# A change to a kernel

A Trainium2 kernel in raw Bass. Each change is traced through the code before it is run; then its result is given, and at the end why.

## The inputs

From the reference program:

~~~python
D_MODEL = 2048
BATCH = 1
SEQ = 256
DEPTH = 2
N_MIXERS = 2
N_RET_LAYERS = (DEPTH + 1) // 2
N_MLA_LAYERS = DEPTH // 2
EPS = 1e-6
ROPE_BASE = 10000.0
BLOCK = 128
RET_HEADS = 8
RET_DK = D_MODEL // RET_HEADS
RET_DV = 2 * RET_DK
RET_WIDTH = RET_HEADS * RET_DV
RET_QK = RET_HEADS * RET_DK
RET_IN = 2 * RET_QK + 2 * RET_WIDTH
MLA_HEADS = 16
MLA_NOPE = 128
MLA_ROPE = 64
MLA_V = 128
MLA_Q_RANK = 512
MLA_KV_RANK = 512
MLA_WIDTH = MLA_HEADS * MLA_V
MLA_IN = MLA_Q_RANK + MLA_KV_RANK + MLA_ROPE + MLA_WIDTH
DEPTH_2 = 1
HEAD_DIM = 64
N_FOX_HEADS = 16
N_DIL_HEADS = 16
FOX_WIDTH = N_FOX_HEADS * HEAD_DIM
DIL_WIDTH = N_DIL_HEADS * HEAD_DIM
MIX_WIDTH = FOX_WIDTH + DIL_WIDTH
ROPE_THETA = 500000.0
ROPE_DIM = HEAD_DIM // 4
DILATED_PAIRS = ((128, 1), (512, 4), (2048, 16))
Q_BLOCK = 128
PEER_HEADS = 8
PEER_N_KEYS = 128
PEER_N_EXPERTS = PEER_N_KEYS * PEER_N_KEYS
PEER_KEY_DIM = 256
PEER_HALF = PEER_KEY_DIM // 2
PEER_TOPK = 16
PEER_TOKEN_BLOCK = 128
def setup_inputs(seed=0):
    out = dict(first_inputs(seed))
    for name, value in second_inputs(seed + 1).items():
        if name != "x":
            out[name + "_2"] = value
    return out
def setup_inputs(seed=0):
    import zlib
    import numpy as np
    out = dict(_drawn_inputs(seed))
    spreads = {}
    factors = {'ada_b': 3.973,
     'ret_gn_g': 4.089,
     'mla_q_norm_g': 8.0,
     'mla_kv_norm_g': 7.938,
     'fox_out_gain_2': 19.013,
     'dil_out_gain_2': 18.431,
     'ffn_norm_gain_2': 34.31,
     'final_norm_gain_2': 7.443}
    for name, (base, spread) in spreads.items():
        noise = np.random.default_rng([zlib.crc32(name.encode()), seed]).standard_normal(out[name].shape)
        drawn = base * np.exp(spread * noise) if base else spread * noise
        out[name] = jnp.asarray(drawn.astype(out[name].dtype))
    for name, factor in factors.items():
        out[name] = (out[name] * factor).astype(out[name].dtype)
    return out
~~~

## The kernel

This version passes the check below. Parts that the changes do not touch are left out, as marked.

~~~python
from contextlib import ExitStack
import numpy as np
import concourse.bass as bass
from concourse import mybir
from concourse.alu_op_type import AluOpType as ALU
F = mybir.dt.float32
FR = mybir.dt.float32r
I32 = mybir.dt.int32
U32 = mybir.dt.uint32
ACT = mybir.ActivationFunctionType
# ... lines 11 to 16 stand in the diff
C2 = 0.0019350051879882812
C3 = 3.0199157663e-07
MAGIC = 12582912.0
PI_IN = 3.1415925
K_ID, K_ONE, K_PM, K_PD, K_TRI = 0, 128, 256, 384, 512
# ... lines 22 to 29 stand in the diff
    pm = np.zeros((128, 128), np.float32)
    pd = np.zeros((128, 128), np.float32)
    for b in (0, 64):
# ... lines 33 to 46 left out
    t[:, K_CM:K_CM + 384] = both(k <= q, np.zeros((256, 256), np.float32))
    count = ((q - k <= 128) & (k <= q)).astype(int) + ((k <= q) & ((q - k) % 4 == 0)) + ((k <= q) & ((q - k) % 16 == 0))
    t[:, K_DM:K_DM + 384] = both(count > 0, np.log(np.maximum(count, 1)).astype(np.float32))
    inv = (500000.0 ** (-np.arange(0, 16, 2) / 16)).astype(np.float32)
    ang = np.arange(256, dtype=np.float32)[None, :] * inv[:, None]
    for b in (0, 8, 64, 72):
        t[b:b + 8, K_DC:K_DC + 256] = np.cos(ang.astype(np.float64))
        t[b:b + 8, K_DS:K_DS + 256] = np.sin(ang.astype(np.float64))
    for b in (16, 80):
        t[b:b + 48, K_DC:K_DC + 256] = 1.0
# ... lines 57 to 62 stand in the diff
    return t, dec.astype(np.float32).reshape(128, 2048)
class Sig:
    def __init__(self, sem, keys, step=1):
        self.sem, self.step, self.made = sem, step, 0
        self.place = {k: i + 1 for i, k in enumerate(keys)}
    def at(self, key):
        return self.sem, self.step * self.place[key]
    def to(self, key):
        self.made += 1
        assert self.place[key] == self.made, (key, self.made)
        return self.sem, self.step
# ... lines 74 to 76 left out
    def to(self):
        self.n += 1
        return self.sem, 1
    def at(self):
        return self.sem, self.n
def flat(x):
    return x.rearrange("p a b -> p (a b)")
def build(nc, A, out):
    ctx = ExitStack()
    with ctx:
        def sem(name):
            return ctx.enter_context(nc.semaphore(name))
        def sig(name, keys, step=1):
            return Sig(sem(name), keys, step)
        def dma_sig(name, keys=("all",)):
            return Sig(sem(name), keys, 16)
# ... lines 93 to 101 left out
        bank = [ps[:, i, :] for i in range(8)]
        def at(off, *shape, of=arena):
            n = int(np.prod(shape))
            (lo_, _), seg = next((k, v) for k, v in of.items() if k[0] <= off and off + n <= k[1])
            a = seg[:, off - lo_:off - lo_ + n]
            if len(shape) == 2:
                a = a.rearrange("p (a b) -> p a b", a=shape[0])
            if len(shape) == 3:
                a = a.rearrange("p (a b c) -> p a b c", a=shape[0], b=shape[1])
            return a
        KB = 256
        X = at(0, 2, D)
        HT = (at(16 * KB, 16, 256, of=arena_r), at(32 * KB, 16, 256, of=arena_r))
        RAWS = 48 * KB
        HLS = 80 * KB
        YG = 112 * KB
        GBA = at(144 * KB, D)
        GBB = at(152 * KB, D)
        W = 160 * KB
# ... lines 121 to 126 left out
        IDN = cst[:, K_ID:K_ID + 128]
# ... lines 128 to 135 left out
        LBO = small[0]
# ... lines 137 to 140 left out
        st = sm(64)
# ... lines 142 to 145 left out
        epsc = sm(1)
        SQ = sm(2, 4)
# ... lines 148 to 174 left out
        RT = [at(144 * KB + 512 + 512 * i, 512) for i in range(2)]
        OS = (at(16 * KB, 16, 256, of=arena_r), at(32 * KB, 16, 256, of=arena_r))
        DM, DC, DS = GBA[:, 0:384], GBA[:, 384:640], GBA[:, 640:896]
        O = at(YG, 2, D)
        FV, DV = at(YG + 4096, 2, 1024), at(YG + 6144, 2, 1024)
        FQ, FK, DQ, DK = (at(W + i * 2048, 8, 256) for i in range(4))
        RAW2 = [at(152 * KB, 512), at(144 * KB + 1408, 512)]
        RT2 = [at(152 * KB + 512 + 512 * i, 512) for i in range(2)]
        LF, LA, LM = (at(152 * KB + 1536 + 32 * i, 2, 16) for i in range(3))
        CTT, NCT = at(144 * KB + 896, 256), at(144 * KB + 1152, 256)
# ... lines 185 to 209 stand in the diff
        def rows(src, k0, nk, c, n):
            return src[k0:k0 + nk * 128, c:c + n].rearrange("(k p) n -> p k n", p=128)
        def unit(src, k0, c, n=512, nk=2):
            return lambda ap: [(ap[:, 0:nk * n].rearrange("p (k n) -> p k n", k=nk), rows(src, k0, nk, c, n))]
        ticks = []
        def addw(fns, n=1024):
            for fn in fns:
                plan.append(("w", n, fn, None))
                if ticks and sum(p[0] == "w" for p in plan) % 9 in (1, 3, 5, 7, 8):
                    plan.append(ticks.pop(0))
        def ada_entry(layer, g, u):
            return ("ada", 1024, unit(A["ada_w"][layer], u * 256, g * 512), (layer, g, u))
        def cols512(src, c, nu=8):
# ... lines 223 to 313 left out
        def acc_of(layer, g):
            j = turn_of(layer, g)
            return [GBB[:, j * 512 + h * 1024:(j + 1) * 512 + h * 1024] for h in range(2)] + [GBA[:, j * 512:(j + 1) * 512]]
        before = {}
# ... lines 318 to 321 left out
        for i, p in enumerate(plan):
            if p[0] == "ada" and p[3][0:2] not in first and p[3][2] == 7:
                nxt = next((w for w, e in enumerate(entry_of) if e > i), NW)
# ... lines 325 to 333 stand in the diff
        ada_v = sig("ada_v", ada_entries)
        ada_g = sig("ada_g", [i for i in ada_entries if plan[i][3][0:2] in first and plan[i][3][2] % 2])
        summed = sig("summed", groups)
# ... lines 337 to 398 left out
        hn_made = sig("hn_made", range(2))
        key_turned, key_copied = sig("key_turned", range(4)), sig("key_copied", range(4))
        query_copied = sig("query_copied", [(g, p) for g in range(4) for p in range(2)])
        quads = [(t, g) for t in range(2) for g in range(4)]
        sel_scored, sel_copied = sig("sel_scored", quads), sig("sel_copied", quads)
        sel_ranked = sig("sel_ranked", [(t, f) for t in range(2) for f in range(2)])
# ... lines 405 to 411 stand in the diff
        def bank_of_pair(x, p):
            return bank[BANK_OF[x, p]]
        def raw_of(w):
# ... lines 415 to 417 left out
            return parts[w % 4][0][:, 0:plan[entry_of[w]][1]]
        def lo_of(w):
            return parts[w % 4][1][:, 0:plan[entry_of[w]][1]]
# ... lines 421 to 428 stand in the diff
            for x, (name, n) in enumerate((("c", 16), ("norm_g", 32), ("attn_norm_gain_2", 16), ("ffn_norm_gain_2", 16),
                                           ("mla_q_norm_g", 4), ("mla_kv_norm_g", 4), ("fox_out_gain_2", 8),
                                           ("dil_out_gain_2", 8))):
                sp.dma_start(ROWA[r0:r0 + n, :], A[name].rearrange("a (n p) -> (a n) p", p=128)).then_inc(*d_rows.to(x))
                r0 += n
            sp.dma_start(ROWB[0:96, :], A["ada_b"].rearrange("a (n p) -> (a n) p", p=128)).then_inc(*d_rows.to(8))
            sp.dma_start(ROWB[96:128, :], A["ret_gn_g"].rearrange("a (n p) -> (a n) p", p=128)).then_inc(*d_rows.to(9))
            for i, (kind, n, fn, info) in enumerate(plan):
                if i >= 8:
                    o = i - 8
                    if plan[o][0] == "w":
                        sp.wait_ge(*lo_made.at(w_of[o]))
                    elif plan[o][0] == "ada":
                        sp.wait_ge(*ada_v.at(o))
                        if o in ada_g.place:
                            sp.wait_ge(*ada_g.at(o))
                    else:
# ... lines 446 to 451 stand in the diff
            sp.wait_ge(*d_out.at(1))
        def gpsimd(g):
            g.dma_start(X, A["x"][0].rearrange("(t p) d -> p t d", p=128)).then_inc(*d_x.to("all"))
            g.dma_start(PI.bitcast(I32), A["positions"][0].partition_broadcast(128)).then_inc(*d_pos.to("all"))
            g.dma_start(flat(DTAB), A["decay"]).then_inc(*d_dec.to("all"))
            g.dma_start(fb, A["forget_bias_2"][0].partition_broadcast(128)).then_inc(*d_fb.to("all"))
            steps = Chain(sem("pool_steps"))
            spare = GBA[:, 1024:1536]
            g.wait_ge(*cact_made.at(0))
            for i in ada_entries:
# ... lines 462 to 467 left out
                if u == 1:
# ... lines 469 to 471 left out
                    g.tensor_scalar(acc, w, cact[:, k:k + 1], None, ALU.mult).then_inc(*ada_g.to(i))
                else:
                    g.wait_ge(*ada_g.at(entry_of_ada[layer, gr, u - 2]))
                    g.wait_ge(*landed[i])
                    g.tensor_scalar(spare, w, cact[:, k:k + 1], None, ALU.mult).then_inc(*steps.to())
                    g.wait_ge(*steps.at())
                    g.tensor_tensor(acc, acc, spare, ALU.add).then_inc(*ada_g.to(i))
            g.wait_ge(*att_out.at(("M", 15)))
            g.wait_ge(*rotated.at(("M", 3)))
            g.dma_start(GBA, A["final_norm_g"].partition_broadcast(128)).then_inc(*d_fg.to("all"))
            g.wait_ge(*fin_scaled.at((3, 1)))
# ... lines 483 to 501 stand in the diff
                if w >= NW:
                    return
# ... lines 504 to 506 left out
                s.copy(hi_of(w), raw_of(w)).then_inc(*hi_made.to(w))
            def turn(x, p, scale, bias, dst):
# ... lines 509 to 524 left out
                s.copy(flat(dst[0][:, 2 * p:2 * p + 2, :]), T).then_inc(*turn_hi.to((x, p)))
            def norm(x, col):
                s.activation(st[:, col:col + 2], st[:, col:col + 2], ACT.Sqrt, bias=epsc).then_inc(*root.to(x))
                s.wait_ge(*rstd.at(x))
                for n in range(4):
                    sl = slice(n * 512, (n + 1) * 512)
                    s.activation(XN[:, 1, sl], X[:, 1, sl], ACT.Copy, scale=st[:, col + 1:col + 2]).then_inc(*scaled_a.to((x, n)))
            def project_out(x, w0, units):
                for n in range(4):
                    for u in range(units):
                        cast(w0 + n * units + u + 4)
                    for t in range(2):
# ... lines 537 to 539 left out
                        s.activation(SQJ[t], X[:, t, n * 512:(n + 1) * 512], ACT.Square, scale=float(D) ** -0.5,
                                     accum_out=SQ[:, t, n:n + 1]).then_inc(*out_sq.to((x, n, t)))
            def gate_copy(y, g):
                s.wait_ge(*gate_sum.at((y, g)))
                s.copy((GBA, GBB)[y][:, g * 512:(g + 1) * 512], bank[7]).then_inc(*gate_row.to((y, g)))
            def exps(x, i):
                L, j = LB[i % 2], i % 2
                for t, (c0, c1) in enumerate(halves2):
                    s.wait_ge(*maxed.at((x, i, t)))
                    s.activation(L[:, c0:c1], L[:, c0:c1], ACT.Exp, bias=mn[:, j, t:t + 1], scale=-1.0,
                                 accum_out=sums[:, j, t:t + 1]).then_inc(*expd.to((x, i, t)))
            def flip_copy(x, i):
# ... lines 552 to 554 left out
                s.copy(PTB[i % 2], bank[6][:, 0:384]).then_inc(*flip_copied.to((x, i)))
            s.wait_ge(*col_a.at(0))
            s.activation(cact, colA[:, 0:16], ACT.Silu).then_inc(*cact_made.to(0))
            s.wait_ge(*d_x.at("all"))
            s.wait_ge(*eps_set.at(0))
            s.wait_ge(*col_b.at(0))
            s.activation(XN[:, 0, :], X[:, 0, :], ACT.Square, scale=float(D) ** -0.5, accum_out=st[:, 0:1]).then_inc(*sq_a.to("N0"))
# ... lines 562 to 579 left out
            def v_copy(h):
                w = 21 if h == 0 else 24 * h + 15
                for t in range(2):
                    s.wait_ge(*(used_up if t else first_bank).at(w))
                    s.copy(VV[:, t, :], bank[2 + t]).then_inc(*v_copied.to((h, t)))
            def g_act(h):
# ... lines 586 to 588 left out
                for p in range(2):
                    s.wait_ge(*(used_up if p else first_bank).at(w))
                    s.activation(flat(SG[:, 2 * p:2 * p + 2, :]), bank[4 + p], ACT.Silu).then_inc(*g_silu.to((h, p)))
            def ret_roots(h):
                for t in range(2):
                    s.wait_ge(*ret_var.at((h, t)))
                    s.activation(st[:, 8 + t:9 + t], mv[:, t, 1:2], ACT.Sqrt, bias=epsc).then_inc(*ret_root.to((h, t)))
# ... lines 596 to 624 left out
            for part in range(2):
# ... lines 626 to 630 left out
                for t in range(2):
                    c = 4 + 2 * part + t
                    s.wait_ge(*(used_up if t else first_bank).at(w0 + 7))
                    s.activation(CTOK[:, t, part * 512:(part + 1) * 512], bank[2 * part + t], ACT.Square,
                                 scale=float(512) ** -0.5, accum_out=st[:, c:c + 1]).then_inc(*steps.to())
# ... lines 636 to 700 left out
            s.activation(st[:, 10:12], st[:, 10:12], ACT.Sqrt, bias=epsc).then_inc(*root.to("X"))
            for n in range(4):
                for t in range(2):
# ... lines 704 to 706 left out
                    s.activation(SQJ[t], X[:, t, n * 512:(n + 1) * 512], ACT.Square, scale=float(D) ** -0.5,
                                 accum_out=SQ[:, t, n:n + 1]).then_inc(*fin_sq.to((n, t)))
# ... lines 709 to 717 left out
            s.activation(LA, LA, ACT.Ln, bias=1.0).then_inc(*forget_ln.to(0))
            for g in range(6):
# ... lines 720 to 722 left out
                for p in range(2):
                    s.wait_ge(*(used_up if p else first_bank).at(w0 + 7))
                    src = bank[FOX_BANK[g] + p]
# ... lines 726 to 732 left out
            def dil_groups():
                for g in range(6):
# ... lines 735 to 740 left out
                    for p in range(2):
                        s.wait_ge(*(used_up if p else first_bank).at(w0 + 7))
                        if g < 4:
                            k = 2 * g + p
                            if k >= 2:
                                s.wait_ge(*rotated.at(("D", k - 2)))
                            s.copy(RAW2[k % 2], bank[b0 + p]).then_inc(*rot_copied.to(("D", k)))
                        else:
                            s.copy(DV[:, p, (g - 4) * 512:(g - 3) * 512], bank[b0 + p]).then_inc(*dv_copied.to((g - 4, p)))
# ... lines 750 to 764 left out
            for t, part in mixes:
                c = 16 + 2 * t + part
                s.wait_ge(*att_out.at(("L", 15)))
                s.activation(at(W + (2 * t + part) * 1024, 1024), O[:, t, part * 1024:(part + 1) * 1024], ACT.Square,
                             scale=float(1024) ** -0.5, accum_out=st[:, c:c + 1]).then_inc(*steps.to())
                s.wait_ge(*steps.at())
                s.activation(st[:, c:c + 1], st[:, c:c + 1], ACT.Sqrt, bias=epsc).then_inc(*mix_root.to((t, part)))
# ... lines 772 to 779 left out
            def sel_copy(t, g):
# ... lines 781 to 783 left out
                s.copy(SC[:, g * 512:(g + 1) * 512], bank[g]).then_inc(*sel_copied.to((t, g)))
            s.wait_ge(*turn_lo.at(("E", 7)))
            for g in range(4):
# ... lines 787 to 791 left out
                for p in range(2):
                    s.wait_ge(*(used_up if p else first_bank).at(PQW + 8 * g + 7))
                    c = 4 * g + 2 * p
                    s.copy(flat(QT[:, c:c + 2, :]), bank[4 + 2 * (g % 2) + p]).then_inc(*query_copied.to((g, p)))
            for t in range(2):
                for g in range(4):
                    if (t, g) not in ((0, 0), (0, 1)):
                        sel_copy(t, g)
# ... lines 800 to 812 stand in the diff
            def entries(end):
                while cursor[0] < end:
                    i = cursor[0]
# ... lines 816 to 818 left out
                    elif plan[i][0] == "w":
                        w = w_of[i]
                        v.wait_ge(*hi_made.at(w))
                        v.tensor_tensor(lo_of(w), raw_of(w), hi_of(w).bitcast(F), ALU.subtract).then_inc(*lo_made.to(w))
# ... lines 823 to 841 left out
            def modulation(layer, g):
# ... lines 843 to 845 left out
                v.tensor_tensor(mod[:, c:c + 4], bank[7][:, o:o + 4], colB[:, c:c + 4], ALU.add).then_inc(*modded.to((layer, g)))
# ... lines 847 to 851 left out
            def turn(x, p, scale, bias, dst):
# ... lines 853 to 867 left out
                v.tensor_tensor(l, T, h.bitcast(F), ALU.subtract).then_inc(*turn_lo.to((x, p)))
            def norm(x, col):
                v.wait_ge(*root.at(x))
                v.reciprocal(st[:, col:col + 2], st[:, col:col + 2]).then_inc(*rstd.to(x))
# ... lines 872 to 874 left out
                for n in range(4):
                    sl = slice(n * 512, (n + 1) * 512)
                    v.tensor_scalar(XN[:, 0, sl], X[:, 0, sl], st[:, col:col + 1], None, ALU.mult).then_inc(*scaled_v.to((x, n)))
            def mean_square(x, col, last):
                v.wait_ge(*last)
                v.tensor_reduce(st[:, col:col + 2], SQ, AX.X, ALU.add).then_inc(*mean_sq.to(x))
# ... lines 881 to 889 left out
            def project_out(x, w0, units, gate):
                for n in range(4):
# ... lines 892 to 894 left out
                    for t in range(2):
                        xs = X[:, t, n * 512:(n + 1) * 512]
                        v.wait_ge(*(used_up if t else first_bank).at(w0 + n * units + units - 1))
                        if gate is None:
                            v.tensor_tensor(xs, bank[b0 + t], xs, ALU.add).then_inc(*out_added.to((x, n, t)))
                        else:
                            if n:
                                v.wait_ge(*out_added.at((x, n - 1, t)))
                            v.tensor_tensor(OT[:, t, :], bank[b0 + t], gate[:, n * 512:(n + 1) * 512],
                                            ALU.mult).then_inc(*out_read.to((x, n, t)))
                            v.wait_ge(*out_read.at((x, n, t)))
                            v.tensor_tensor(xs, OT[:, t, :], xs, ALU.add).then_inc(*out_added.to((x, n, t)))
# ... lines 907 to 1160 left out
            for n in range(4):
                for t in range(2):
                    xs = X[:, t, n * 512:(n + 1) * 512]
# ... lines 1164 to 1227 left out
            for t, part in mixes:
# ... lines 1229 to 1231 left out
                v.reciprocal(st[:, c:c + 1], st[:, c:c + 1]).then_inc(*steps.to())
                v.wait_ge(*steps.at())
                v.tensor_scalar(ap, ap, st[:, c:c + 1], None, ALU.mult).then_inc(*mix_normed.to((t, part)))
# ... lines 1235 to 1242 left out
            v.wait_ge(*d_ff.at("all"))
            v.wait_ge(*turn_lo.at(("E", 7)))
            for t in range(2):
                if t:
                    v.wait_ge(*scaled_a.at(("E", 3)))
                v.tensor_tensor(HN[:, t, :], HN[:, t, :], GBB, ALU.mult).then_inc(*hn_made.to(t))
            for g in range(4):
                v.wait_ge(*key_turned.at(g))
                v.tensor_copy(flat(KT[:, 4 * g:4 * g + 4, :]), bank[g]).then_inc(*key_copied.to(g))
            def top16(src, val, idx, wk, done):
                v.max(val[:, 0:8], src).then_inc(*steps.to())
                yield
                v.wait_ge(*steps.at())
                v.max_index(idx[:, 0:8], val[:, 0:8], src).then_inc(*steps.to())
                yield
                v.wait_ge(*steps.at())
                v.match_replace(wk, val[:, 0:8], src, -3.0e38).then_inc(*steps.to())
# ... lines 1260 to 1266 left out
            def select(t):
                for f in range(2):
# ... lines 1269 to 1278 left out
                    v.tensor_copy(IDF[:, a, :], IDX[:, a, :].bitcast(U32)).then_inc(*steps.to())
                    yield
                    v.wait_ge(*steps.at())
                    v.tensor_tensor(CA.rearrange("p h (i j) -> p h i j", i=16),
                                    V2[:, :, 0, :].unsqueeze(3).broadcast_to([128, 4, 16, 16]),
                                    V2[:, :, 1, :].unsqueeze(2).broadcast_to([128, 4, 16, 16]), ALU.add).then_inc(*steps.to())
# ... lines 1285 to 1288 left out
                    s6 = slice(64 * f, 64 * f + 64)
# ... lines 1290 to 1292 left out
                    v.tensor_scalar(II[1][:, s6].bitcast(U32), TC[:, s6].bitcast(U32), 15, None, ALU.bitwise_and).then_inc(*steps.to())
                    yield
                    E4 = EQ.rearrange("p (h k) i -> p h k i", h=4)
                    for p in range(2):
                        v.wait_ge(*steps.at())
                        v.tensor_copy(IF[p][:, s6], II[p][:, s6].bitcast(U32)).then_inc(*steps.to())
                        yield
                        v.wait_ge(*steps.at())
                        v.tensor_tensor(EQ, IF[p][:, s6].unsqueeze(2).broadcast_to([128, 64, 16]),
                                        IOTA.unsqueeze(1).broadcast_to([128, 64, 16]), ALU.is_equal).then_inc(*steps.to())
                        yield
                        v.wait_ge(*steps.at())
                        v.tensor_tensor(E4, E4, I2[:, :, p, :].unsqueeze(2).broadcast_to([128, 4, 16, 16]),
# ... lines 1306 to 1315 stand in the diff
                v.tensor_tensor(GT[t], TV, TV[:, :, 0:1].broadcast_to([128, 8, 16]), ALU.subtract).then_inc(*gate_in.to(t))
                yield
                v.wait_ge(*gate_exp.at(t))
                v.tensor_reduce(GS, GT[t], AX.X, ALU.add).then_inc(*steps.to())
                yield
                v.wait_ge(*steps.at())
                v.reciprocal(GS, GS).then_inc(*steps.to())
                yield
                v.wait_ge(*steps.at())
                v.tensor_tensor(GT[t], GT[t], GS.unsqueeze(2).broadcast_to([128, 8, 16]), ALU.mult).then_inc(*gate_made.to(t))
                v.wait_ge(*gate_made.at(t))
# ... lines 1327 to 1332 left out
            for g in range(4):
                for u in range(8):
                    step(PQW + 8 * g + u)
                    if g >= 2 and u % 2:
                        for _ in range(8):
                            if left:
                                next(choice)
                                left -= 1
# ... lines 1341 to 1372 stand in the diff
                if free[b]:
                    pe.wait_ge(*free[b])
            def three(o, l, r, start, stop):
# ... lines 1376 to 1452 left out
            def gate_rows(y, g):
# ... lines 1454 to 1456 left out
                pe.matmul(bank[7], ONES, flat(DG), start=True, stop=True).then_inc(*gate_sum.to((y, g)))
                free[7] = gate_row.at((y, g))
            pe.wait_ge(*d_cst.at("all"))
            pe.wait_ge(*d_rows.at(9))
            pe.transpose(bank[0][:, 0:104], ROWA[0:104, :], IDN[0:104, 0:104])
            pe.transpose(bank[0][:, 128:256], ROWB, IDN).then_inc(*cols.to(0))
# ... lines 1463 to 1715 left out
            for x, qT, kT, vt in (("X", FQ, FK, FV), ("L", DQ, DK, DV)):
# ... lines 1717 to 1747 left out
                if x == "X":
                    for _ in work:
                        pass
                    pe.wait_ge(*rotated.at(("D", 7)))
# ... lines 1752 to 1776 left out
            for g in range(4):
# ... lines 1778 to 1785 left out
                for p in range(2):
                    free[b0 + p] = query_copied.at((g, p))
            for t in range(2):
# ... lines 1789 to 1794 stand in the diff
        block.scalar(scalar)
        block.vector(vector)
        block.tensor(tensor)
_INS = ["x", "c", "positions", "ada_w", "ada_b", "norm_g", "ret_w_in", "ret_gn_g", "ret_w_out", "mla_w_in",
        "mla_q_norm_g", "mla_w_uq", "mla_kv_norm_g", "mla_w_ukv", "mla_w_out", "final_norm_g", "attn_norm_gain_2",
        "w_in_2", "forget_bias_2", "fox_out_gain_2", "dil_out_gain_2", "w_out_2", "ffn_norm_gain_2",
        "peer_query_2", "peer_sub_keys_2", "peer_down_2", "peer_up_2", "final_norm_gain_2"]
def kernel(**inputs):
    import concourse.bacc as _bacc
    from concourse.bass_utils import run_bass_kernel_spmd as _run
    nc = _bacc.Bacc("TRN2", target_bir_lowering=False, num_devices=1)
    arrays, A = {}, {}
# ... lines 1807 to 1812 stand in the diff
    out = nc.dram_tensor("out_0", (1, 256, D), F, kind="ExternalOutput").ap()
    build(nc, A, out)
    r = _run(nc, [arrays], core_ids=[0])
    return r.results[0]["out_0"]
~~~

## The check

Each version is built for the chip and then run in the instruction-level simulator with its race detector on. The run must end, and the outputs must be finite and agree with the reference within bounds. A version can fail by a data race, a semaphore race, a deadlock, NaN or inf, wrong values, a read of memory that it has not written, or a refusal by the build. The simulator fills memory that was never written with NaN and refuses most reads of bytes that still belong to an earlier tile. The race detector takes semaphore waits and drains, with what follows from them, as order. Queue order serves between TensorE's matmuls and transposes, except in the row-tile case below; on another engine it does not order a compute instruction's write after an earlier compute instruction's read, whatever the distance. It also counts as data races, when nothing orders them, two engines on one PSUM bank and 32-partition quadrant, reads included; two matmuls from different row tiles of one tiling mode into one bank and quadrant; and two Pool instructions in which different Q7 cores both read or both write the same 16 partitions, the cores being counted from each operand's start partition. A wait on an engine's compute instruction covers its earlier compute instructions. Most reads of SBUF or PSUM bytes last written under another tensor's name are refused, padding included.

## Change 1, to the kernel above

~~~diff
--- before.py
+++ after.py
@@ -11,6 +11,9 @@
 AX = mybir.AxisListType
 D = 2048
 NG = 8
+DCOL = 1024
+NU = 6
+NS = 4
 EPS = 1e-6
 TWO_PI_INV = 0.15915494309189535
 C1 = 6.28125
@@ -22,8 +25,10 @@
 K_CM, K_INV, K_IOTA = 640, 1024, 1026
 K_DM, K_DC, K_DS = 1042, 1426, 1682
 K_END = 1938
+K_STEP = 1938
+K_ALL = 2066
 def tables():
-    t = np.zeros((128, K_END), np.float32)
+    t = np.zeros((128, K_ALL), np.float32)
     p = np.arange(128)
     t[:, K_ID:K_ID + 128] = np.eye(128)
     t[:, K_ONE:K_ONE + 128] = 1.0
@@ -57,6 +62,7 @@
     t[:, K_INV] = (10000.0 ** (-np.arange(0, 256, 2) / 256)).astype(np.float32)
     t[:, K_INV + 1] = (10000.0 ** (-np.arange(0, 64, 2) / 64)).astype(np.float32)[p % 32]
     t[:, K_IOTA:K_IOTA + 16] = np.arange(16)
+    t[:, K_STEP:K_ALL] = np.arange(128)
     g = np.log1p(-np.exp2(-5.0 - np.arange(8)))
     n = np.arange(256)[None, :] - p[:, None]
     dec = np.stack([np.where(n >= 0, np.exp(a * np.maximum(n, 0)), 0.0) for a in g], axis=1) / 16.0
@@ -185,25 +191,36 @@
         HN = XN
         QT = at(YG + 4096, 16, 256)
         KT = at(W, 16, 128)
-        JUNK = at(16 * KB, D)
-        pz = [W + 2048]
-        def pt_(*shape):
-            o = pz[0]
-            pz[0] += int(np.prod(shape))
-            return at(o, *shape)
-        SC, CA, EQ = pt_(D), pt_(4, 256), pt_(64, 16)
-        VAL, IDX, IDF = pt_(16, 16), pt_(16, 16), pt_(16, 16)
-        WK = GBA[:, 768:1024]
-        TV, TC = pt_(8, 16), pt_(128)
+        SC = at(W + 2048, D)
+        def column(o):
+            cell = [o]
+            def take_(*shape):
+                a = at(cell[0], *shape)
+                cell[0] += int(np.prod(shape))
+                return a, cell[0]
+            return take_
+        scratch, kept = column(W + 4096), column(192 * KB + K_DM)
+        CA, EQ = scratch(4, 256)[0], scratch(64, 16)[0]
+        VAL, IDX, IDF = scratch(16, 16)[0], scratch(16, 16)[0], scratch(16, 16)[0]
+        TV, TC = scratch(8, 16)[0], scratch(128)[0]
+        WK, scratch_end = scratch(256)
+        assert scratch_end <= 192 * KB, scratch_end
         II = [GBA[:, 128 * i:128 + 128 * i] for i in range(2)]
         IF = [GBA[:, 256 + 128 * i:384 + 128 * i] for i in range(2)]
-        EF = [GBA[:, 512 + 128 * i:640 + 128 * i] for i in range(2)]
-        EI = [pt_(128) for _ in range(2)]
-        GT = [pt_(8, 16) for _ in range(2)]
-        HD = [pt_(128) for _ in range(2)]
-        GS = pt_(8)
-        assert pz[0] <= 192 * KB, pz[0]
+        EF = [[GBA[:, 512 + 256 * t + 128 * i:640 + 256 * t + 128 * i] for i in range(2)] for t in range(2)]
+        EI, GT, HD, CFT, IXT = ([kept(*n)[0] for _ in range(2)] for n in ((128,), (8, 16), (128,), (128,), (2, 128)))
+        GS, STEP = kept(8)[0], kept(128)[0]
+        G16, kept_end = kept(128)
+        assert kept_end <= LBO + 4 * 384, kept_end
         gbuf = [at(RAWS + i * 2048, D) for i in range(NG)]
+        ubuf = [at(144 * KB + 1024 * i, D - DCOL) for i in range(2)] + [at(YG + 1024 * i, D - DCOL) for i in range(4)]
+        sbuf = [at(W + 4096 + DCOL * i, DCOL) for i in range(NS)]
+        OH1 = [at(152 * KB + 512 * i, 4, 128) for i in range(2)]
+        OH2 = [at(152 * KB + 1024 + 512 * i, 4, 128) for i in range(2)]
+        CO = [[(0, 64, at(16 * KB, 64, 128)), (64, 32, at(YG + 4096, 32, 128)), (96, 32, at(W, 32, 128))],
+              [(0, 64, at(RAWS, 64, 128)), (64, 64, at(HLS, 64, 128))]]
+        def coef_of(t, i2):
+            return next(ap[:, i2 - a, :] for a, n, ap in CO[t] if a <= i2 < a + n)
         plan = []
         raws = [at(RAWS + i * 1024, 1024) for i in range(8)]
         parts = [(at(HLS + i * 2048, 1024, of=arena_r), at(HLS + i * 2048 + 1024, 1024, of=arena_r)) for i in range(4)]
@@ -325,9 +342,11 @@
                 sum_after[nxt - 4 + 2] = p[3][0:2]
         d_cst, d_rows = dma_sig("d_cst"), dma_sig("d_rows", range(10))
         d_x, d_pos, d_dec, d_fb = (dma_sig(n) for n in ("d_x", "d_pos", "d_dec", "d_fb"))
-        d_fg, d_tab, d_ff, d_f2 = (dma_sig(n) for n in ("d_fg", "d_tab", "d_ff", "d_f2"))
+        d_fg, d_tab, d_ff, d_f2, d_step = (dma_sig(n) for n in ("d_fg", "d_tab", "d_ff", "d_f2", "d_step"))
         d_out = dma_sig("d_out", range(2))
-        d_g = [dma_sig(f"d_g{i}", range(64)) for i in range(NG)]
+        d_g = [dma_sig(f"d_g{i}", range(32)) for i in range(NG)]
+        d_u = [dma_sig(f"d_u{i}", range(43)) for i in range(NU)]
+        d_s = [dma_sig(f"d_s{i}", range(32)) for i in range(NS)]
         hi_made = sig("hi_made", range(NW))
         lo_made = sig("lo_made", range(NW))
         used_up = sig("used_up", range(NW))
@@ -405,7 +424,18 @@
         chosen = sig("chosen", [(t, f) for t in range(2) for f in range(2)])
         gate_in, gate_exp, gate_made = sig("gate_in", range(2)), sig("gate_exp", range(2)), sig("gate_made", range(2))
         rows_used = sig("rows_used", range(512))
-        gelud = sig("gelud", range(2))
+        gelud, coef_made = sig("gelud", range(2)), sig("coef_made", range(2))
+        index_turned, index_copied = sig("index_turned", range(2)), sig("index_copied", range(2))
+        coef_turned, coef_copied = sig("coef_turned", range(2)), sig("coef_copied", range(2))
+        fours = [(t, q) for t in range(2) for q in range(32)]
+        first_hot_a, first_hot_v = sig("first_hot_a", fours[0:32]), sig("first_hot_v", fours[32:])
+        second_less, second_hot = sig("second_less", fours), sig("second_hot", fours)
+        built, stored = sig("built", fours), sig("stored", fours)
+        block_used = sig("block_used", range(127))
+        dense_made = sig("dense_made", range(4))
+        gain_made = sig("gain_made", [0])
+        dense_added = sig("dense_added", range(4))
+        last_sq, last_sum = sig("last_sq", range(2)), sig("last_sum", range(2))
         last_root, last_made = sig("last_root", range(2)), sig("last_made", range(2))
         BANK_OF = {(x, p): 6 + p % 2 if x == "N0" else (6, 7, 0, 1)[p] if x == "C" else (4 + p) % 8 for x, p in pairs}
         GATE_BANK, FOX_BANK = (4, 6, 4, 6), (2, 4, 6, 0, 2, 4)
@@ -421,8 +451,7 @@
         def bc2(a):
             return a.unsqueeze(1).broadcast_to([128, 2, 256])
         halves2 = ((0, 128), (128, 384))
-        down, up = A["peer_down_2"][0], A["peer_up_2"][0]
-        picks = [(tab, t, j) for tab in range(2) for t in range(2) for j in range(128)]
+        down, up_rows, up_blocks = A["peer_down_2"][0], A["up_rows"], A["up_blocks"]
         def sync(sp):
             sp.dma_start(cst, A["table"][:, 0:K_DM]).then_inc(*d_cst.to("all"))
             r0 = 0
@@ -446,6 +475,11 @@
                         sp.wait_ge(*key_turned.at(2 * (o - key_entry) + 1))
                 for dst, src in fn(raws[i % 8]):
                     sp.dma_start(dst, src).then_inc(wsem[i % 8], 16)
+            sp.wait_ge(*gate_made.at(1))
+            for b in range(128):
+                if b >= NS:
+                    sp.wait_ge(*block_used.at(b - NS))
+                sp.dma_start(sbuf[b % NS], up_blocks[b]).then_inc(*d_s[b % NS].to(b // NS))
             for t in range(2):
                 sp.wait_ge(*last_made.at(t))
                 sp.dma_start(out[0][t * 128:(t + 1) * 128, :], X[:, t, :]).then_inc(*d_out.to(t))
@@ -483,19 +517,46 @@
             g.dma_start(GBA[:, 0:896], A["table"][:, K_DM:K_END]).then_inc(*d_tab.to("all"))
             g.wait_ge(*att_out.at(("L", 15)))
             g.dma_start(GBB, A["ffn_norm_gain_2"][0].partition_broadcast(128)).then_inc(*d_ff.to("all"))
-            g.wait_ge(*hn_made.at(1))
-            g.dma_start(GBB, A["final_norm_gain_2"].partition_broadcast(128)).then_inc(*d_f2.to("all"))
+            g.dma_start(STEP, A["table"][:, K_STEP:K_ALL]).then_inc(*d_step.to("all"))
+            g.dma_start(G16[0:16, :], A["final_norm_gain_2"].rearrange("(n p) -> n p", p=128)).then_inc(*d_f2.to("all"))
+            def second_half(t, q):
+                if (t, q) == (0, 0):
+                    g.wait_ge(*d_step.at("all"))
+                    g.wait_ge(*hn_made.at(1))
+                if q == 0:
+                    g.wait_ge(*index_copied.at(t))
+                if 32 * t + q >= 2:
+                    g.wait_ge(*built.at(fours[32 * t + q - 2]))
+                g.tensor_tensor(OH2[q % 2], STEP.unsqueeze(1).broadcast_to([128, 4, 128]),
+                                IXT[t][:, 1, 4 * q:4 * q + 4].unsqueeze(2).broadcast_to([128, 4, 128]),
+                                ALU.subtract).then_inc(*second_less.to((t, q)))
             g.wait_ge(*query_copied.at((3, 1)))
-            for n, (tab, t, j) in enumerate(picks):
-                i = n % NG
+            for n in range(256):
+                i, t, j = n % NG, n // 128, n % 128
                 if j % 64 == 0:
                     g.wait_ge(*chosen.at((t, j // 64)))
                 if n >= NG:
                     g.wait_ge(*rows_used.at(n - NG))
                 g.indirect_dma_start(
-                    out=gbuf[i], out_offset=None, in_=up if tab else down,
+                    out=gbuf[i], out_offset=None, in_=down,
                     in_offset=bass.IndirectOffsetOnAxis(ap=EI[t][:, j:j + 1].bitcast(U32), axis=0)
                 ).then_inc(*d_g[i].to(n // NG))
+                if t and j >= 16 and j % 3 == 1 and j // 3 - 5 < 32:
+                    second_half(0, j // 3 - 5)
+            for n in range(256):
+                i, t, j = n % NU, n // 128, n % 128
+                if n == 0:
+                    g.wait_ge(*index_copied.at(1))
+                elif n == 2:
+                    g.wait_ge(*rows_used.at(255))
+                if n >= NU:
+                    g.wait_ge(*rows_used.at(256 + n - NU))
+                g.indirect_dma_start(
+                    out=ubuf[i], out_offset=None, in_=up_rows,
+                    in_offset=bass.IndirectOffsetOnAxis(ap=EI[t][:, j:j + 1].bitcast(U32), axis=0)
+                ).then_inc(*d_u[i].to(n // NU))
+                if 2 <= n < 34:
+                    second_half(1, n - 2)
         def scalar(s):
             steps = Chain(sem("act_steps"))
             def cast(w):
@@ -800,13 +861,62 @@
                 s.wait_ge(*gate_in.at(t))
                 s.activation(GT[t], GT[t], ACT.Exp).then_inc(*gate_exp.to(t))
             for t in range(2):
+                s.wait_ge(*index_turned.at(t))
+                s.mul(IXT[t][:, 0, :], bank[4 + t][:, 0:128], 1.0 if t else -1.0)
+                s.copy(IXT[t][:, 1, :], bank[4 + t][:, 128:256]).then_inc(*index_copied.to(t))
+            def store(t, q):
+                s.wait_ge(*built.at((t, q)))
+                src = bank[6 + q % 2].rearrange("p (t i) -> p i t", t=4)
+                for a, n, ap in CO[t]:
+                    r = s.copy(ap[:, :, 4 * q:4 * q + 4], src[:, a:a + n, :])
+                r.then_inc(*stored.to((t, q)))
+            for t in range(2):
                 s.wait_ge(*rows_used.at(128 * t + 127))
                 s.activation(HD[t], HD[t], ACT.Gelu_apprx_tanh).then_inc(*gelud.to(t))
+                s.wait_ge(*coef_turned.at(t))
+                s.copy(CFT[t], bank[4 + t][:, 256:384]).then_inc(*coef_copied.to(t))
+                if t == 0:
+                    s.wait_ge(*d_step.at("all"))
+                    s.wait_ge(*coef_copied.at(0))
+                for q in range(33):
+                    o1, o2 = OH1[q % 2], flat(OH2[q % 2])
+                    if q < 32:
+                        s.wait_ge(*second_less.at((t, q)))
+                        if t == 0:
+                            if q >= 2:
+                                s.wait_ge(*built.at((0, q - 2)))
+                            for k in range(4):
+                                c = 4 * q + k
+                                s.activation(o1[:, k, :], STEP, ACT.Abs, bias=IXT[0][:, 0, c:c + 1])
+                        s.activation(o2, o2, ACT.Abs).then_inc(*steps.to())
+                        s.wait_ge(*steps.at())
+                        if t == 0:
+                            s.activation(flat(o1), flat(o1), ACT.Relu, scale=-1.0, bias=1.0)
+                        s.activation(o2, o2, ACT.Relu, scale=-1.0, bias=1.0).then_inc(*second_hot.to((t, q)))
+                        if t == 0:
+                            s.wait_ge(*second_hot.at((t, q)))
+                            for k in range(4):
+                                c = 4 * q + k
+                                r = s.activation(o1[:, k, :], o1[:, k, :], ACT.Copy, scale=CFT[0][:, c:c + 1])
+                            r.then_inc(*first_hot_a.to((0, q)))
+                    if q:
+                        store(t, q - 1)
             for t in range(2):
                 s.wait_ge(*rows_used.at(256 + 128 * t + 127))
-                s.activation(SC, X[:, t, :], ACT.Square, scale=float(D) ** -0.5, accum_out=st[:, 24 + t:25 + t]).then_inc(*steps.to())
+                s.activation(at(RAWS, D - DCOL), X[:, t, DCOL:], ACT.Square, scale=float(D) ** -0.5,
+                             accum_out=st[:, 24 + 3 * t:25 + 3 * t]).then_inc(*steps.to())
                 s.wait_ge(*steps.at())
-                s.activation(st[:, 24 + t:25 + t], st[:, 24 + t:25 + t], ACT.Sqrt, bias=epsc).then_inc(*last_root.to(t))
+            for t in range(2):
+                for b in range(2):
+                    c = 24 + 3 * t + 1 + b
+                    s.wait_ge(*dense_added.at(2 * t + b))
+                    r = s.activation(at(RAWS, 512), X[:, t, b * 512:(b + 1) * 512], ACT.Square, scale=float(D) ** -0.5,
+                                     accum_out=st[:, c:c + 1])
+                    r.then_inc(*(last_sq.to(t) if b else steps.to()))
+                    s.wait_ge(*(last_sq.at(t) if b else steps.at()))
+            for t in range(2):
+                s.wait_ge(*last_sum.at(t))
+                s.activation(st[:, 30 + t:31 + t], st[:, 30 + t:31 + t], ACT.Sqrt, bias=epsc).then_inc(*last_root.to(t))
         def vector(v):
             steps = Chain(sem("dve_steps"))
             cursor = [0]
@@ -1306,10 +1416,10 @@
                                         ALU.mult).then_inc(*steps.to())
                         yield
                         v.wait_ge(*steps.at())
-                        v.tensor_reduce(EF[p][:, s6], EQ, AX.X, ALU.add).then_inc(*steps.to())
+                        v.tensor_reduce(EF[t][p][:, s6], EQ, AX.X, ALU.add).then_inc(*steps.to())
                         yield
                     v.wait_ge(*steps.at())
-                    v.scalar_tensor_tensor(out=EI[t][:, s6].bitcast(U32), in0=EF[0][:, s6], scalar=128.0, in1=EF[1][:, s6],
+                    v.scalar_tensor_tensor(out=EI[t][:, s6].bitcast(U32), in0=EF[t][0][:, s6], scalar=128.0, in1=EF[t][1][:, s6],
                                            op0=ALU.mult, op1=ALU.add).then_inc(*chosen.to((t, f)))
                     v.wait_ge(*chosen.at((t, f)))
                     yield
@@ -1341,32 +1451,55 @@
             while left:
                 next(choice)
                 left -= 1
-            for n, (tab, t, j) in enumerate(picks):
+            for n in range(256):
+                t, j = n // 128, n % 128
                 if n:
                     next(choice, None)
                     next(choice, None)
                 v.wait_ge(*d_g[n % NG].at(n // NG))
-                if tab == 0:
-                    if n:
-                        v.wait_ge(*rows_used.at(n - 1))
-                    v.tensor_tensor_reduce(JUNK, gbuf[n % NG], HN[:, t, :], 1.0, 0.0, ALU.mult, ALU.add,
-                                           HD[t][:, j:j + 1]).then_inc(*rows_used.to(n))
-                else:
-                    if j == 0:
-                        v.wait_ge(*gelud.at(t))
-                        v.wait_ge(*gate_made.at(t))
-                        v.tensor_tensor(HD[t], HD[t], flat(GT[t]), ALU.mult).then_inc(*steps.to())
-                        v.wait_ge(*steps.at())
-                    v.wait_ge(*rows_used.at(n - 1))
-                    v.scalar_tensor_tensor(out=X[:, t, :], in0=gbuf[n % NG], scalar=HD[t][:, j:j + 1], in1=X[:, t, :],
-                                           op0=ALU.mult, op1=ALU.add).then_inc(*rows_used.to(n))
-                    if j == 127:
-                        v.wait_ge(*last_root.at(t))
-                        v.reciprocal(st[:, 24 + t:25 + t], st[:, 24 + t:25 + t]).then_inc(*steps.to())
-                        v.wait_ge(*steps.at())
-                        v.wait_ge(*d_f2.at("all"))
-                        v.scalar_tensor_tensor(out=X[:, t, :], in0=X[:, t, :], scalar=st[:, 24 + t:25 + t], in1=GBB,
-                                               op0=ALU.mult, op1=ALU.mult).then_inc(*last_made.to(t))
+                v.tensor_tensor_reduce(gbuf[n % NG], gbuf[n % NG], HN[:, t, :], 1.0, 0.0, ALU.mult, ALU.add,
+                                       HD[t][:, j:j + 1]).then_inc(*rows_used.to(n))
+                if j == 127:
+                    v.wait_ge(*gelud.at(t))
+                    v.wait_ge(*gate_made.at(t))
+                    v.tensor_tensor(HD[t], HD[t], flat(GT[t]), ALU.mult).then_inc(*coef_made.to(t))
+                    v.wait_ge(*coef_made.at(t))
+            for n in range(256):
+                t, j = n // 128, n % 128
+                v.wait_ge(*d_u[n % NU].at(n // NU))
+                if n:
+                    v.wait_ge(*rows_used.at(256 + n - 1))
+                v.scalar_tensor_tensor(out=X[:, t, DCOL:], in0=ubuf[n % NU], scalar=HD[t][:, j:j + 1], in1=X[:, t, DCOL:],
+                                       op0=ALU.mult, op1=ALU.add).then_inc(*rows_used.to(256 + n))
+                if 2 <= n < 34:
+                    q = n - 2
+                    if q == 0:
+                        v.wait_ge(*coef_copied.at(1))
+                    v.wait_ge(*built.at(fours[30 + q]))
+                    for k in range(4):
+                        c = 4 * q + k
+                        r = v.tensor_scalar(OH1[q % 2][:, k, :], STEP, IXT[1][:, 0, c:c + 1], CFT[1][:, c:c + 1],
+                                            ALU.is_equal, ALU.mult)
+                    r.then_inc(*first_hot_v.to((1, q)))
+            for t in range(2):
+                for b in range(2):
+                    xs = X[:, t, b * 512:(b + 1) * 512]
+                    v.wait_ge(*dense_made.at(2 * t + b))
+                    v.tensor_tensor(xs, bank[2 * t + b], xs, ALU.add).then_inc(*dense_added.to(2 * t + b))
+            v.wait_ge(*gain_made.at(0))
+            for t in range(2):
+                v.wait_ge(*last_sq.at(t))
+                v.tensor_reduce(st[:, 30 + t:31 + t], st[:, 24 + 3 * t:27 + 3 * t], AX.X, ALU.add).then_inc(*last_sum.to(t))
+            for t in range(2):
+                v.wait_ge(*last_root.at(t))
+                v.reciprocal(st[:, 30 + t:31 + t], st[:, 30 + t:31 + t]).then_inc(*steps.to())
+                v.wait_ge(*steps.at())
+                v.wait_ge(*dense_added.at(2 * t + 1))
+                for b in range(4):
+                    xs = X[:, t, b * 512:(b + 1) * 512]
+                    r = v.scalar_tensor_tensor(out=xs, in0=xs, scalar=st[:, 30 + t:31 + t], in1=bank[4 + b],
+                                               op0=ALU.mult, op1=ALU.mult)
+                r.then_inc(*last_made.to(t))
         def tensor(pe):
             free = [None] * 8
             def take(b):
@@ -1789,6 +1922,49 @@
                 for g in range(4):
                     if (t, g) not in ((0, 0), (0, 1)):
                         sel_scores(t, g)
+            for t in range(2):
+                take(4 + t)
+                pe.wait_ge(*chosen.at((t, 1)))
+                for p in range(2):
+                    r = pe.transpose(bank[4 + t][:, p * 128:(p + 1) * 128], EF[t][p], IDN)
+                r.then_inc(*index_turned.to(t))
+                free[4 + t] = index_copied.at(t)
+            take(6)
+            take(7)
+            for t in range(2):
+                take(4 + t)
+                pe.wait_ge(*coef_made.at(t))
+                pe.transpose(bank[4 + t][:, 256:384], HD[t], IDN).then_inc(*coef_turned.to(t))
+                free[4 + t] = coef_copied.at(t)
+                for q in range(32):
+                    b = 6 + q % 2
+                    take(b)
+                    pe.wait_ge(*(first_hot_v if t else first_hot_a).at((t, q)))
+                    pe.wait_ge(*second_hot.at((t, q)))
+                    for k in range(4):
+                        r = pe.matmul(bank[b][:, k * 128:(k + 1) * 128], OH1[q % 2][:, k, :], OH2[q % 2][:, k, :],
+                                      start=True, stop=True)
+                    r.then_inc(*built.to((t, q)))
+                    free[b] = stored.at((t, q))
+            for b in range(4, 8):
+                take(b)
+            pe.wait_ge(*d_f2.at("all"))
+            for n in range(16):
+                r = pe.matmul(bank[4 + n // 4][:, (n % 4) * 128:(n % 4 + 1) * 128], IDN[0:16, n:n + 1].broadcast_to([16, 128]),
+                              G16[0:16, :], start=True, stop=True)
+            r.then_inc(*gain_made.to(0))
+            for b in range(4):
+                take(b)
+            for i2 in range(128):
+                pe.wait_ge(*d_s[i2 % NS].at(i2 // NS))
+                for t in range(2):
+                    for b in range(2):
+                        r = pe.matmul(bank[2 * t + b], coef_of(t, i2), sbuf[i2 % NS][:, b * 512:(b + 1) * 512],
+                                      start=i2 == 0, stop=i2 == 127)
+                        if i2 == 127:
+                            r.then_inc(*dense_made.to(2 * t + b))
+                if i2 < 127:
+                    r.then_inc(*block_used.to(i2))
         block = ctx.enter_context(nc.Block())
         block.sync(sync)
         block.gpsimd(gpsimd)
@@ -1807,6 +1983,9 @@
     table, decay = tables()
     every = {n: np.ascontiguousarray(inputs[n]) for n in _INS}
     every["table"], every["decay"] = table, decay
+    rows = every.pop("peer_up_2")[0]
+    every["up_rows"] = np.ascontiguousarray(rows[:, DCOL:])
+    every["up_blocks"] = np.ascontiguousarray(rows[:, 0:DCOL].reshape(128, 128, DCOL).transpose(1, 0, 2))
     for name, a in every.items():
         arrays[f"in_{name}"] = a
         A[name] = nc.dram_tensor(f"in_{name}", a.shape, mybir.dt.from_np(a.dtype), kind="ExternalInput").ap()
~~~

### Trace

1. The diff, in order.
- Constants: `DCOL`, `NU`, `NS`; table columns `K_STEP`..`K_ALL` hold 0..127.
- Layout: `JUNK` goes; `SC` at W+2048; scratch from W+4096; `kept` from 192 KB+`K_DM`; `EF` per t; `ubuf` (6), `sbuf` (4), `OH1`, `OH2`, `CO`.
- Semaphores: `d_step`, `d_u`, `d_s`, shorter `d_g`, and the one-hot, block, dense and final-norm signals.
- SP: 128 block loads into `sbuf`.
- Pool: `STEP` and `G16` loads, 256 down gathers, 256 up gathers, `second_half`.
- ACT: index copies, stores into `CO`, squares with scratch at `RAWS`.
- DVE: in-place dot, half-width accumulation, first hots, dense add, final norm.
- PE: transposes, one-hot products in banks 6 and 7, gains in banks 4 to 7, dense product in banks 0 to 3.
- Host: `peer_up_2` split into `up_rows` and `up_blocks`.

2. Space. Scratch adds 1024+1024+256·3+128+128+256 = 3328 words to W+4096, below W+8192. `kept` takes 256·4+512+8+128+128 = 1800 words. The bound is `LBO + 4 * 384`, and `LBO` comes from omitted lines. The builder's assert guards it, and nothing printed shows it failing.

3. Can `sbuf` loads destroy scratch still in use? Blocks 0 to 3 land on W+4096..W+8192. SP first runs `sp.wait_ge(*gate_made.at(1))`, which is DVE's last step of selection for t=1. Later `b` waits `block_used.at(b - NS)`, so b=4 waits block 0 and b=127 waits block 123. This closes.

4. Do the up gathers hit live bytes? `ubuf[0]` covers GBA 0..1023, with `II`, `IF` and `EF`. `index_copied.at(1)` follows the transposes of `EF`, which follow `chosen` (1,1). `ubuf[2..5]` cover the `YG` words where HN is expected, and n=2 waits `rows_used.at(255)`. From n=6 on, `rows_used.at(256 + n - 6)` frees the slot; n=255 waits 505. These are ordered.

5. One-hot buffers. For t=0, q=0 and 1 start fresh in GBB after `hn_made(1)` on Pool and after `rows_used(127)` on ACT. At q=2 both writers wait `built` (0,0). In t=1 q=0, DVE waits `built.at(fours[30])`, the last user of slot 0; q=31 waits fours[61] = (1,29). ACT's Abs and Relu are separated by `steps`, and the Copy by `second_hot`. No stale read appears.

6. Can Pool and DVE stall each other? `second_half(0, 2)` comes at t=1, j=22 (n=150), waiting `built` (0,0), which needs `chosen` (1,1) because PE turns both indices first. DVE makes two `next(choice)` calls per row, so reaches about 302 plus those made earlier. Twelve `top16` runs per half and the remaining yields come to roughly 75 per half, about 300 for four halves. Part of the generator text is omitted, yet with the up to 64 calls made in the query phase the supply exceeds the need. `built` (0,30) needs `second_half(0,30)`, issued at j=106, before DVE's up loop. No cycle is found.

7. Where do coefficients go? `CO[0]` uses 16..48 KB, YG+4096.. and W..W+4095. Those hold old HT, `QT`, `KT` and `SC`; PE has finished `sel_scores` and DVE its selection before `built` (0,0). `CO[1]` is `(0, 64, at(RAWS, 64, 128))` and `(64, 64, at(HLS, 64, 128))`, over the `gbuf` slots. ACT stores them only after `rows_used.at(255)`. The stores are ordered.

8. Who reads and overwrites `CO[1]` afterwards? PE reads `coef_of(t, i2)`; for t=1 and i2=0 that is `RAWS` words 0..127, for i2=7 words 896..1023, for i2=63 words 8064..8191. ACT, after its last store, runs `s.wait_ge(*rows_used.at(256 + 128 * t + 127))`, then `s.activation(at(RAWS, D - DCOL), X[:, t, DCOL:], ACT.Square, ...)`. The output is `RAWS` words 0..1023: exactly the coefficients of i2=0..7 for t=1. Is this write after the reads by any wait?

9. The waits available to ACT for t=0 amount to `rows_used.at(383)`. That is DVE row n=127 of the up loop. DVE's waits up to there are `d_u`, `rows_used`, `coef_copied(1)` and `built.at(fours[30 + q])`, the last being (1,29) at n=33. ACT itself has waited `built` (1,31). `built` (1,31) precedes the gain and dense matmuls on PE, so it gives no order with the dense reads. `block_used` is waited only by SP. `dense_made` is first waited by DVE after row 255. Pool gathers wait only `rows_used`. So no chain leads from PE's i2=0..7 reads to ACT's first square. The t=1 square waits `rows_used.at(511)`, again free of `dense_made`.

10. Is there an order the other way? In the gain and dense phase PE waits `d_s`, `d_f2` and, through `take`, `stored`, `coef_copied` and `sel_copied`; none follows the square. The access pair is therefore unordered in both directions. In time the reads probably come first, since stores end near row 33 and the square starts after row 127; timing is no order for the detector. The later `at(RAWS, 512)` squares do wait `dense_added`, which follows `dense_made` on i2=127, so they are covered. A correction to a possible reading: `block_used(7)` would have covered the pair, but ACT does not meet it through any engine before that square.

11. The tail. Gains: `IDN[0:16, n:n+1]` broadcast against `G16` gives gain n·128+j on every partition, four slices per bank. The Trainium skill's page on PSUM says `first_mm` clears bits and leaves data, so earlier slices survive. The final DVE op has one PSUM input, which that page allows. `st` columns 24..29 and the sums at 30 and 31 do not overlap. Dense bank groups are four separate banks with `start` only at i2=0.

12. Weighing. The arithmetic and values look consistent, and the assert on `kept_end` is the only unseen space risk. The fault that stands on every schedule is ACT's scratch write into `RAWS` words 0..1023 against PE's reads of `CO[1]` for i2=0..7. The forecast is a data race report, with values likely right in simulated time.

Verdict before the run: it fails with a data race (chance of passing: 6 in 100).

### Result

The version failed with a data race.

~~~text
RaceCondition: Single-core race (core 0)
WRITE(s48_52) without proper synchronization with prior op READ(s48_52) which is PE instruction #11100, but this WRITE is only synchronized with PE instructions through #11080.
Prior Instruction I-25751 :  PE Matmult out=[dt.float32@ps_set+1536:[[4096, 128], [1, 512]]] in=[dt.float32@s160_58_set+4608:[[8192, 128], [1, 512]], dt.float32@s48_52_set:[[8192, 128], [1, 128]]] start_tensor_calc=True stop_tensor_calc=False tile_size=(128, 128) tile_position=(0, 0)  update:S[block_used]++1
Current Instruction I-7655 : ACT Activation wait:S[rows_used]>=384 out=[dt.float32@s48_52_set:[[8192, 128], [1, 1024]], dt.float32@s192_60_set+3730:[[3840, 128], [1, 1]]] in=[dt.float32@s0_49_set+1024:[[4096, 128], [1, 1024]], 0, 0.02209708691207961, 0] func=ActivationFunctionType.Square  update:S[act_steps]++1
~~~

## Trying a fix

Steps 8 to 10 found this. The WRITE is ACT's square for t=0, waiting `rows_used`>=384 and filling 1024 words of s48_52, the `RAWS` region; the READ is PE #11100, the i2=0, t=1 matmul into `bank[3]`. Only PE through #11080 is ordered. ACT needs `block_used.at(7)`.

~~~diff
--- before.py
+++ after.py
@@ -904,4 +904,5 @@
             for t in range(2):
                 s.wait_ge(*rows_used.at(256 + 128 * t + 127))
+                s.wait_ge(*block_used.at(7))
                 s.activation(at(RAWS, D - DCOL), X[:, t, DCOL:], ACT.Square, scale=float(D) ** -0.5,
                              accum_out=st[:, 24 + 3 * t:25 + 3 * t]).then_inc(*steps.to())
~~~

Words 0..1023 hold i2=0..7 at 128 words each. `block_used.at(7)` is a count of eight, and its increment sits on the last matmul of i2=7, so every overlapping read precedes both squares. PE needs nothing from ACT after the stores, so no cycle arises; later increments follow the counted ones on PE. The later 512-word squares already wait `dense_added`. The remaining risk is a hidden fault in the tail or in the values. Chance of passing: 85 in 100.

The patched version passed the check.

The run confirms the wait: the race is gone, the values agree with the reference and nothing stalls; the patched version was not run on a chip. The patch cures the fault. It gives up the freedom of ACT's first square to run before PE has finished blocks 0 to 7. The wait in the second pass adds no order, since ACT has already met that count, so one wait ahead of the loop would also serve.

## Why change 1 failed

The deciding rule is the check's: a write needs a chain of waits or drains from an earlier read on another engine. The Trainium skill's overview calls unsynchronised concurrent access to the same memory a real hazard. Before the change the last square wrote `SC`, which no printed PE instruction reads, and its `rows_used` wait followed DVE's selection, so a DVE row counter was enough there.

On a chip a late PE would multiply squares as coefficients; whether timing would allow it is not run.

The trace in hindsight. The forecast was right. Steps 8 and 9 decided it: the square covers coefficients that PE still has to read, and no wait reaches ACT from the dense reads.

Step 9 is false in one clause, "Pool gathers wait only `rows_used`": the first up gather waits `index_copied.at(1)`, the down gathers also wait `chosen`, and `second_half` waits `built`. None of these follows a dense matmul, so the finding stands.

Step 6's "roughly 75 per half" and its twelve `top16` runs rest on left-out generator lines. It also takes too late a deadline: ACT gives `gelud` (0) only after `index_turned` (1), which needs `chosen` (1,1), and DVE waits for `gelud` (0) after row 127, when the loop has made 254 calls, not 302. The pass of the patched version settles that doubt, and step 2's about `LBO`, since no stall or assert appeared.

To carry over. When a late scratch output is placed over a region that now holds matmul operands, find the chain of waits that leads from the last matmul that reads the overwritten words to the scratch write. A wait on an earlier matmul does not cover it, and another engine's row counter covers it only if a chain of waits or drains leads from that last matmul, or from a later matmul or transpose, to that engine's counted instruction.
